# A change to a kernel

A Trainium2 kernel in raw Bass. Each change is traced through the code before it is run; then its result is given, and at the end why.

## The inputs

From the reference program:

~~~python
D_MODEL = 1024
BATCH = 1
SEQ = 512
DEPTH = 1
ATTN_HEADS = 8
ATTN_KV_HEADS = 2
ATTN_HEAD_DIM = 64
Q_PER_KV = ATTN_HEADS // ATTN_KV_HEADS
WINDOW = 128
ATTN_BLOCK = WINDOW
ATTN_WIDTH = ATTN_HEADS * ATTN_HEAD_DIM
KV_WIDTH = ATTN_KV_HEADS * ATTN_HEAD_DIM
HGRN_HEADS = 4
HGRN_KEY_DIM = 128
HGRN_VAL_DIM = 128
HGRN_WIDTH = HGRN_HEADS * HGRN_VAL_DIM
HGRN_KEY_WIDTH = HGRN_HEADS * HGRN_KEY_DIM
HGRN_CHUNK = 32
MIX_WIDTH = ATTN_WIDTH + HGRN_WIDTH
IN_SPLITS = [ATTN_WIDTH, KV_WIDTH, KV_WIDTH, HGRN_KEY_WIDTH, HGRN_KEY_WIDTH, HGRN_WIDTH, HGRN_WIDTH]
IN_WIDTH = sum(IN_SPLITS)
N_GROUPS = 4
EXPERTS_PER_GROUP = 8
N_EXPERTS = N_GROUPS * EXPERTS_PER_GROUP
TOP_K = 2
EXPERT_FF = D_MODEL // 4
NORM_EPS = 1e-6
NEG_INF = -1e30
CTX_LEN = 256
GRID_W = 64
SGU_WIDTH = 1024
SGU_GROUPS = 8
SGU_GROUP_DIM = SGU_WIDTH // SGU_GROUPS
CHUNK = 128
TINY_DIM = 64
ATTN_BLOCK_2 = 128
ROPE_BASE = 10000.0
NA_HEADS = 16
NA_HEAD_DIM = 32
NA_WIDTH = NA_HEADS * NA_HEAD_DIM
def setup_inputs(seed=0):
    out = dict(first_inputs(seed))
    for name, value in second_inputs(seed + 1).items():
        if name != "x":
            out[name + "_2"] = value
    return out
def setup_inputs(seed=0):
    import zlib
    import numpy as np
    out = dict(_drawn_inputs(seed))
    spreads = {}
    factors = {'ln1_pre': 2.955,
     'ln1_post': 3.207,
     'ln2_post': 13.303,
     'attn_out_norm': 3.31,
     'hgrn_lb': 8.0,
     'hgrn_out_norm': 3.701,
     'b_router_group': 8.0,
     'b_router_expert': 3.698,
     'b_in_2': 15.474,
     'sgu_ln_b_2': 82.647,
     'na_rpb_2': 29.793,
     'attn_sinks': 8.0,
     'ctx_2': 25.84,
     'b_ada_2': 3.023,
     'sgu_ln_g_2': 9.554,
     'sgu_b_s_2': 9.303,
     'c_ctx_2': 6.795,
     'tiny_w_o_2': 3.37,
     'b_router_2': 3.001}
    for name, (base, spread) in spreads.items():
        noise = np.random.default_rng([zlib.crc32(name.encode()), seed]).standard_normal(out[name].shape)
        drawn = base * np.exp(spread * noise) if base else spread * noise
        out[name] = __import__('jax').numpy.asarray(drawn.astype(out[name].dtype))
    for name, factor in factors.items():
        out[name] = (out[name] * factor).astype(out[name].dtype)
    return out
~~~

## The kernel

This version passes the check below. Parts that the changes do not touch are left out, as marked.

~~~python
import concourse.bass as bass
from concourse import mybir
from contextlib import ExitStack
F32 = mybir.dt.float32
F32R = mybir.dt.float32r
I32 = mybir.dt.int32
U32 = mybir.dt.uint32
ALU = mybir.AluOpType
ACT = mybir.ActivationFunctionType
AXX = mybir.AxisListType.X
EPS = 1e-6
NEG = -1e30
class Queue:
    def __init__(self, sem):
        self.sem, self.items, self.n = sem, [], 0
    def do(self, fn, *toks):
        self.n += 1
        self.items.append((fn, tuple(flat(toks)), self.sem, 1))
        return (self.sem, self.n)
    def load(self, fn, sem, *toks):
        self.items.append((fn, tuple(flat(toks)), sem, 16))
    def last(self):
        return (self.sem, self.n)
    def emit(self, eng, seen):
        for fn, toks, sem, inc in self.items:
# ... lines 26 to 29 left out
            fn().then_inc(sem, inc)
class Loop:
    def __init__(self, queues, count, limit, toks, mark, read, soft, lazy, ahead):
# ... lines 33 to 36 left out
        self.queues, self.count, self.limit, self.toks = queues, count, limit, tuple(flat(toks))
        self.index = None
        self.per = {}
        for q in queues:
            for _, _, sem, inc in q.items:
                self.per[id(sem)] = (sem, self.per.get(id(sem), (sem, 0))[1] + inc)
    def emit(self, eng, which, seen):
# ... lines 44 to 50 left out
        for _, toks, _, _ in items:
# ... lines 52 to 58 left out
        if items:
            with eng.If(n > 0):
                with eng.Fori(0, n) as i:
# ... lines 62 to 68 left out
                    for fn, toks, sem, inc in items:
# ... lines 70 to 75 left out
                        fn().then_inc(sem, inc)
# ... lines 77 to 90 left out
        self.ap, self.free = ap[:, :], None
# ... lines 92 to 94 left out
    def next(self):
        self.i += 1
        return self.banks[(self.i - 1) % len(self.banks)]
def build(nc, a, out):
    ctx = ExitStack()
    with ctx:
        def sem(name):
            return ctx.enter_context(nc.semaphore(name))
        phases = []
        def queues(tag):
            qs = [Queue(sem(f"s_{n}{tag}")) for n in ("pe", "act", "dve", "pool")] + [Queue(None)]
            return qs
        PE, AC, DV, PO, SP = queues("")
        phases.append([PE, AC, DV, PO, SP])
        pe, act, dve, pool, sp = nc.tensor, nc.scalar, nc.vector, nc.gpsimd, nc.sync
        def snap():
            return [q.last() for q in (PE, AC, DV, PO) if q.n]
# ... lines 112 to 114 left out
        psum = [Bank(ctx.enter_context(nc.psum_tensor(f"ps{i}", [128, 512], F32))) for i in range(8)]
# ... lines 116 to 122 left out
        def tensor_at(name, n, dt, word):
            return nc.alloc_sbuf_tensor_at(name, [128, n], dt, offset=A_AT + 4 * word)[:, :]
        def cut(ap, k):
            return ap.rearrange("p (a b) -> p a b", a=k)
        NS = 6
        ring = [mem(2048) for _ in range(NS)]
        ringsem = [sem(f"s_ring{i}") for i in range(NS + 6)]
        freed = [None] * (NS + 6)
        uses = [0] * (NS + 6)
        turn = list(range(NS))
        def stream(src, n=2048):
# ... lines 134 to 137 left out
            SP.load(lambda: sp.dma_start(dst, src), ringsem[i], freed[i])
# ... lines 139 to 144 left out
        def group(name, pairs):
            s = sem(name)
# ... lines 147 to 149 left out
        X = mem(4096)
        HT_AT = top[0]
        HT = mem(4096)
        ACC_AT = top[0]
        ACC = mem(4096)
        SCR_AT = top[0]
        SCR = mem(4096)
        GA = mem(1024)
# ... lines 158 to 160 left out
        ident = mem(128)
# ... lines 162 to 172 left out
        MOD1 = mem(48)
# ... lines 174 to 180 left out
        eidx = mem(65)
        iota128 = mem(128)
        W2 = mem(256)
        ones = mem(128)
        LOW = top[0]
        x3, ht3, acc3, scr3 = (cut(v, n) for v, n in ((X, 4), (HT, 8), (ACC, 4), (SCR, 4)))
        s_x = sem("s_xin")
# ... lines 188 to 194 left out
        def mm(pairs, outap, toks, start=True, stop=True, check=False):
# ... lines 196 to 201 left out
        def bc(ap, shape):
            return ap.broadcast_to(shape)
        allb = Turn(psum)
# ... lines 205 to 214 left out
        def mod_pair(layer, sec, half):
            src, MOD, bias, width = mod_of[layer]
# ... lines 217 to 250 left out
        def spread(layer, sec, G, toks):
            _, MOD, _, width = mod_of[layer]
            for c in range(8):
                col = MOD[:, (sec * 8 + c) * width:(sec * 8 + c) * width + 1]
                dd = DV.do(lambda c=c, col=col: dve.tensor_scalar(G[:, c * 128:(c + 1) * 128], ident, col, None, ALU.mult),
                           d_mod[layer, sec], toks)
            for half in range(2):
                b = allb.next()
                g = G[:, half * 512:(half + 1) * 512]
                d = mm([(ones, g)], b.ap, [dd, rowsem, b.free])
                b.free = last = DV.do(lambda g=g, b=b: dve.tensor_copy(g, b.ap), d)
            return last
        def row(name, k=128):
            return a[name].partition_broadcast(k)
        def rstd(ss, r, n, width, toks):
            d = DV.do(lambda: dve.tensor_scalar(r, ss, 1.0 / width, EPS, ALU.mult, ALU.add), *toks)
# ... lines 267 to 275 stand in the diff
            d = sumsq([xv[:, t, :] for t in range(nt)], xn[:, 0, :], ss, toks)
            d = rstd(ss, r, nt, 1024, [d])
            ds = [DV.do(lambda t=t: dve.tensor_scalar(xn[:, t, :], xv[:, t, :], r[:, t:t + 1], None, ALU.mult), d)
                  for t in range(nt)]
            for k in range(8):
                b = allb.next()
                for t in range(nt):
                    d = PE.do(lambda k=k, t=t, b=b: pe.transpose(b.ap[:, t * 128:(t + 1) * 128],
                                                               xn[:, t, k * 128:(k + 1) * 128], ident),
                              ds, b.free, g0)
                b.free = d = DV.do(lambda k=k, b=b: dve.tensor_scalar(
                    dst[:, k, :], b.ap[:, 0:nt * 128], G[:, k:k + 1], S[:, k:k + 1], ALU.mult, ALU.add), d, ttoks)
            return d
        def transposes(srcs, dst, n, toks, eng=AC):
            ds = []
            for k in range(n):
                b = allb.next()
                for t in range(4):
                    d = PE.do(lambda k=k, t=t, b=b: pe.transpose(b.ap[:, t * 128:(t + 1) * 128], srcs(t, k), ident),
                              toks, b.free)
                if eng is AC:
                    b.free = AC.do(lambda k=k, b=b: act.activation(dst[:, k, :], b.ap, ACT.Copy), d)
# ... lines 298 to 301 left out
        rowsem = group("s_rows", [
# ... lines 303 to 310 left out
        G1 = mem(8)
        d_g = scale_cols(MOD1, 1, ln1p, G1, 1, 0, d_m1)
        LOW = top[0] = (top[0] + 15) // 16 * 16
        d_ht = norm_T(x3, 4, acc3, G1, MOD1[:, 0:8], ht3, [t_x], [d_g])
# ... lines 315 to 317 left out
        s_z = sem("s_z")
# ... lines 319 to 336 left out
        KD = cut(HT[:, 0:2048], 4)
# ... lines 338 to 345 left out
        def tokm(w, lhs, t, c0, c1, o, b, toks, bias=None):
# ... lines 347 to 365 left out
        b.free = d_k = AC.do(lambda b=b: act.activation(KT, b.ap, ACT.Copy), d)
# ... lines 367 to 369 left out
        freed[slot] = d
        b.free = d_v = DV.do(lambda b=b: dve.tensor_copy(V, cut(b.ap, 4)), d)
# ... lines 372 to 416 left out
        for n in range(4):
            P = PP[n % 2]
# ... lines 419 to 421 left out
            ds = []
# ... lines 423 to 434 left out
            d = DV.do(lambda: dve.tensor_tensor(mx, mx, sinks, ALU.max), d, rowsem)
            d2 = DV.do(lambda: dve.tensor_tensor(es, sinks, mx, ALU.subtract), d)
            d = DV.do(lambda P=P, k0=k0, kw=kw: dve.tensor_tensor(
                P[:, :, k0:256], P[:, :, k0:256], bc(mx.unsqueeze(2), [128, 8, kw]), ALU.subtract), d)
            d2 = AC.do(lambda: act.activation(es, es, ACT.Exp), d2)
            d = AC.do(lambda P=P, k0=k0: act.activation(P[:, :, k0:256], P[:, :, k0:256], ACT.Exp), d)
            d3 = DV.do(lambda P=P, k0=k0: dve.tensor_reduce(ls, P[:, :, k0:256], AXX, ALU.add), d)
            d3 = DV.do(lambda: dve.tensor_tensor(ls, ls, es, ALU.add), d3, d2)
# ... lines 443 to 480 left out
        DC = small[:, 104:168].rearrange("p (h n) -> p h n", h=4)
# ... lines 482 to 489 left out
        for h in range(4):
            db.append(DV.do(lambda h=h: dve.tensor_tensor_scan(B3[:, h, :], scanm, LG[:, h, :], 0.0, ALU.mult, ALU.add),
                            dk, rowsem, attn_done))
            d = AC.do(lambda h=h: act.activation(E3[:, h, :], B3[:, h, :], ACT.Exp), db[h])
            d2 = AC.do(lambda h=h: act.activation(KD[:, h, :], B3[:, h, :], ACT.Exp, scale=-1.0), db[h])
            dq.append(DV.do(lambda h=h: dve.tensor_tensor(QH[:, h, :], QH[:, h, :], E3[:, h, :], ALU.mult), d, d_sig))
            d3 = DV.do(lambda h=h: dve.tensor_copy(DC[:, h, :], E3[:, h, 31:512:32]), d)
# ... lines 497 to 515 left out
        d_a = []
        for t in range(4):
# ... lines 518 to 521 left out
            b.free = DV.do(lambda t=t, b=b: dve.copy_predicated(cut(at3[:, t, :], 4), hm, cut(b.ap, 4)), d, dz, rowsem)
            d_a.append(b.free)
        ST = [cut(LG.rearrange("p a b -> p (a b)")[:, i * 512:(i + 1) * 512], 4) for i in range(3)]
# ... lines 525 to 531 left out
        for t in range(4):
# ... lines 533 to 536 left out
            for j in range(4):
# ... lines 538 to 546 left out
                if n:
                    S = ST[n % 2]
# ... lines 549 to 552 left out
                if n < 15:
                    S2 = ST[(n + 1) % 2]
# ... lines 555 to 565 left out
        for t in range(4):
            hv = cut(acc3[:, t, 512:1024], 4)
            junk = E3[:, t, :]
# ... lines 569 to 579 left out
        allb = Turn(psum)
# ... lines 581 to 584 left out
        s_lp = sem("s_lp")
        LP = LBR
        lpn = [0]
        def post_row(GA, name, d_ga, dst, toks):
            AC.load(lambda: act.dma_start(dst, row(name)), s_lp, toks)
# ... lines 590 to 592 left out
        mixT = transposes(lambda t, k: acc3[:, t, k * 128:(k + 1) * 128], ht3, 8, [hg_done])
        def proj_rows(src, nb, lhs, dsts, toks, fin):
            ds = []
            for i in range(nb):
                slot, w, t = stream(src[i])
                w = cut(w, 8)
                for tp in range(2):
                    b = allb.next()
                    for tt in range(2):
                        d = tokm(w, lhs, 2 * tp + tt, 0, 256, b.ap[:, tt * 256:(tt + 1) * 256], b, [t, toks])
                    b.free = fin(i, tp, b, d)
                    ds.append(b.free)
                freed[slot] = d
            return ds
        d = proj_rows(a["wout1"], 4, ht3, None, mixT, lambda i, tp, b, d: DV.do(
            lambda: dve.tensor_copy(scr3[:, 2 * tp:2 * tp + 2, i * 256:(i + 1) * 256], cut(b.ap, 2)), d, hg_done))
        def add_normed(src, GA, toks, g):
# ... lines 610 to 624 stand in the diff
                d = mm([(ht3[:, k, t * 128:(t + 1) * 128], cut(wr, 8)[:, k, :]) for k in range(8)],
# ... lines 626 to 631 stand in the diff
        gx = cut(take(32), 4)
        gi = cut(take(32).bitcast(U32), 4)
        gf = take(4)
        goh = cut(take(16), 4)
        gsum, gw = take(4), take(4)
        es8 = cut(take(32), 4)
        e8 = cut(take(32), 4)
        ei = cut(take(32).bitcast(U32), 4)
        ef = cut(take(8), 4)
        ez, eq = cut(take(32), 4), take(4)
        ew = cut(take(8), 4)
        es_ = take(4)
        we = cut(take(32), 4)
# ... lines 645 to 650 stand in the diff
        d = DV.do(lambda: dve.tensor_copy(g8[:, :, 0:4], lg[:, :, 0:4]), d, d2)
        for t in range(4):
            d2 = DV.do(lambda t=t: dve.max(gx[:, t, :], g8[:, t, :]), d)
            d2 = DV.do(lambda t=t: dve.max_index(gi[:, t, :], gx[:, t, :], g8[:, t, :]), d2)
        d3 = DV.do(lambda: dve.tensor_copy(gf, gi[:, :, 0]), d2)
        d3 = DV.do(lambda: dve.tensor_tensor(goh, bc(iotas[:, 0:4].unsqueeze(1), [128, 4, 4]),
                                             bc(gf.unsqueeze(2), [128, 4, 4]), ALU.is_equal), d3)
        d = DV.do(lambda: dve.tensor_tensor(g8[:, :, 0:4], lg[:, :, 0:4], bc(gx[:, :, 0:1], [128, 4, 4]), ALU.subtract), d2)
        d = AC.do(lambda: act.activation(g8[:, :, 0:4], g8[:, :, 0:4], ACT.Exp), d)
        d = DV.do(lambda: dve.tensor_reduce(gsum, g8[:, :, 0:4], AXX, ALU.add), d)
        d_gw = DV.do(lambda: dve.reciprocal(gw, gsum), d)
        d = d3
        for g in range(4):
            dst = es8 if g == 0 else w1o
            d = DV.do(lambda g=g, dst=dst: dve.tensor_tensor(dst, lg[:, :, 4 + 8 * g:12 + 8 * g],
                                                           bc(goh[:, :, g:g + 1], [128, 4, 8]), ALU.mult), d)
            if g:
                d = DV.do(lambda: dve.tensor_tensor(es8, es8, w1o, ALU.add), d)
        for t in range(4):
            d2 = DV.do(lambda t=t: dve.max(e8[:, t, :], es8[:, t, :]), d)
            d2 = DV.do(lambda t=t: dve.max_index(ei[:, t, :], e8[:, t, :], es8[:, t, :]), d2)
        d_ef = DV.do(lambda: dve.tensor_copy(ef, ei[:, :, 0:2]), d2)
        d = DV.do(lambda: dve.tensor_tensor(ez, e8, bc(e8[:, :, 0:1], [128, 4, 8]), ALU.subtract), d2)
# ... lines 674 to 676 left out
        d = DV.do(lambda: dve.tensor_tensor(ew, ez[:, :, 0:2], bc(eq.unsqueeze(2), [128, 4, 2]), ALU.mult), d)
# ... lines 678 to 691 left out
        w1v = cut(W1, 4)
        m1v = cut(M1, 4)
        for g in range(4):
            DV.do(lambda g=g: dve.tensor_tensor(m1v[:, :, 8 * g:8 * g + 8], we1, bc(goh[:, :, g:g + 1], [128, 4, 8]),
                                                ALU.mult), d)
            d_w = DV.do(lambda g=g: dve.tensor_tensor(w1v[:, :, 8 * g:8 * g + 8], we, bc(goh[:, :, g:g + 1], [128, 4, 8]),
                                                      ALU.mult), d)
        def moe(experts, toks, HID):
# ... lines 700 to 704 left out
            for e, (sg, su, sd, wcol, d_w) in enumerate(experts):
# ... lines 706 to 711 left out
                for j in range(2):
                    b1, b2 = bg.next(), bg.next()
                    d1 = feat(wg, j, ht3, 512, b1, [tg, toks])
                    d2 = feat(wu, j, ht3, 512, b2, [tu])
# ... lines 716 to 721 left out
                for t in range(4):
                    for half in range(2):
# ... lines 724 to 729 left out
                        elif wcol is None:
                            b.free = DV.do(lambda o=o, b=b: dve.tensor_tensor(o, b.ap, o, ALU.add), d, DV.last())
                        else:
                            b.free = DV.do(lambda o=o, b=b, w=wcol(t): dve.scalar_tensor_tensor(
                                o, b.ap, w, o, ALU.mult, ALU.add), d, d_w, DV.last())
                freed[sl_d] = d
                hfree[e % 2] = d
                first = False
            return snap()
        def hids(n):
            return [cut(mem(1024, n + 1024 * i), 2) for i in range(2)]
        at = LOW + 2600
        XB = [take(1024) for _ in range(2)]
        HB = [take(256) for _ in range(2)]
        TB = [take(256) for _ in range(2)]
        YB = [take(1024) for _ in range(2)]
        DSP = take(1800)
# ... lines 747 to 777 stand in the diff
                v = DSP[:, cursor[0]:cursor[0] + n]
                cursor[0] += n
                return v
            b = allb.next()
            for t in range(4):
                d = mm([(ones, Mk[:, u, :]) for u in range(t)] + [(ltri, Mk[:, t, :])], b.ap[:, t * E:(t + 1) * E],
                       [toks, rowsem, b.free])
            d = mm([(ones, Mk[:, t, :]) for t in range(4)], b.ap[:, 4 * E:5 * E], [])
            pos, cnt = cut(tk(4 * E), 4), tk(E)
            d1 = DV.do(lambda: dve.tensor_copy(pos, cut(b.ap[:, 0:4 * E], 4)), d, toks)
            b.free = d2 = DV.do(lambda: dve.tensor_copy(cnt, b.ap[:, 4 * E:5 * E]), d)
# ... lines 789 to 835 stand in the diff
        def number(P, I, bank, toks, free):
            d = mm([(P[:, t, :], TID[:, t, :]) for t in range(4)], bank.ap[:, 0:2], [toks, bank.free])
            bank.free = e = DV.do(lambda: dve.tensor_scalar(I, bank.ap[:, 0:1], 1024.0, None, ALU.add), d, free)
            return d, e
        def turn_rows(G, X, banks, toks, free):
            ds = []
            for i in range(2):
                b = banks.next()
                for c in range(4):
                    k = 4 * i + c
                    d = PE.do(lambda k=k, c=c, b=b: pe.transpose(b.ap[:, c * 128:(c + 1) * 128],
                                                                 G[:, k * 128:(k + 1) * 128], ident), toks, b.free)
                if i:
                    b.free = DV.do(lambda i=i, b=b: dve.tensor_copy(X[:, i * 512:(i + 1) * 512], b.ap), d, free)
                else:
                    b.free = AC.do(lambda i=i, b=b: act.activation(X[:, i * 512:(i + 1) * 512], b.ap, ACT.Copy), d, free)
                ds.append(b.free)
            return d, ds
        def gate_up(B, X, w, toks, H, bank, free):
            if B == 128:
                d = []
                for q in range(2):
                    d.append(mm([(X[:, k, :], w(k)) for k in range(4 * q, 4 * q + 4)], bank.ap, [toks[q], bank.free],
# ... lines 859 to 945 left out
        def experts(tag, E, B, D, H, gu, dn, Yd, toks):
            per = 128 // B
            U = E // per
            bx, bi, bg, bt, by = Turn(psum[0:2]), psum[2], Turn(psum[3:5]), psum[5], Turn(psum[6:8])
            for b in psum:
                b.free = snap()
            s_y = [sem(f"s_y{tag}{i}") for i in range(2)]
            s_x = [sem(f"s_x{tag}{i}") for i in range(NX)]
# ... lines 954 to 959 left out
            def stage_number(u):
                P, I, G = PB[u % 2], IDX[u % NX], XG[u % NX]
                pos = D["posm"][:, :, per * u:per * u + per]
                P4 = P.rearrange("p t (j s) -> p t j s", j=per)
                d = DV.do(lambda: dve.tensor_tensor(
                    P4, bc(iota128[:, 0:B].unsqueeze(1).unsqueeze(1), [128, 4, per, B]), bc(pos.unsqueeze(3), [128, 4, per, B]),
                    ALU.is_equal), D["d_posm"], rowsem, g[u - 2].pe_i if u >= 2 else toks)
# ... lines 967 to 974 left out
            def stage_gate(e):
# ... lines 976 to 978 left out
                X = cut(XB[e // per % 2], 8)[:, :, B * (e % per):B * (e % per) + B]
# ... lines 980 to 990 left out
            def stage_down(e):
# ... lines 992 to 999 left out
                f[e].y = ds
            def stage_out(e):
                i = e % 2
                for to, fr in static_out(YB[i], Yd[e]):
                    AC.load(lambda to=to, fr=fr: act.dma_start(to, fr), s_y[i], f[e].y)
                    ny[i] += 16
            dz = [PO.do(lambda G=G: pool.memset(G, 0.0), toks) for G in XG]
            for u in range(NX):
                stage_number(u)
            for i in range(NS, len(ring)):
                freed[i] = [freed[i], (s_x[0], 16)]
            stage_rows(0)
            for e in range(E + 2):
                if e < E:
                    stage_gate(e)
                if 0 <= e - 1 < E:
                    stage_turn(e - 1)
                if (e + 1) % per == 0:
                    u = (e + 1) // per
                    if u < U:
                        stage_rows(u)
                    if u + NX - 1 < U and u > 0:
                        stage_number(u + NX - 1)
                if 0 <= e - 1 < E:
# ... lines 1024 to 1029 stand in the diff
            s_w, s_yl, s_xl = [sem(f"s_w{tag}{i}") for i in range(3)], sem(f"s_yl{tag}"), sem(f"s_xl{tag}")
            P, X, H, T, Y = PB[0], XB[0], HB[0], TB[0], YB[0]
            w0, w1, w2 = ring[0], ring[1], ring[2]
            tab = D["tab"]
            held = {}
            def load(n, at):
                if n == 0:
                    held["e"] = sp.value_load(tab[0:1, at()], min_val=0, max_val=E - 1)
                e = held["e"]
                src = (gu[bass.ds(e, 1), 0], gu[bass.ds(e, 1), 1], dn[bass.ds(e, 1)])[n]
                src = src.rearrange("a p n -> (a p) n")
                return sp.dma_start((w0, w1, w2)[n], src)
            gs, S, S2 = D["gs"], D["s1"], D["s2"]
            def slots(toks):
                d = DV.do(lambda: dve.tensor_scalar(S, gs, 0.0, None, ALU.is_ge), toks)
                d2 = DV.do(lambda: dve.tensor_scalar(S2, gs, float(B), None, ALU.is_lt), toks)
                d = DV.do(lambda: dve.tensor_tensor(S, S, S2, ALU.mult), d, d2)
                d = DV.do(lambda: dve.scalar_tensor_tensor(S, gs, 1.0, S, ALU.add, ALU.mult), d)
                d = DV.do(lambda: dve.tensor_reduce(S2[:, :, 0], S, AXX, ALU.max), d)
                d = DV.do(lambda: dve.tensor_scalar(S2[:, :, 0], S2[:, :, 0], -1.0, None, ALU.add), d)
                d = DV.do(lambda: dve.tensor_tensor(P, bc(iota128.unsqueeze(1), [128, 4, 128]), bc(S2[:, :, 0:1], [128, 4, 128]),
                                                    ALU.is_equal), d)
                return DV.do(lambda: dve.tensor_scalar(gs, gs, -float(B), None, ALU.add), d)
# ... lines 1053 to 1060 left out
            PE, AC, DV, PO, SP = qs = queues(tag + "l")
            for b in psum:
                b.free = None
            d, d_x = turn_rows(XG[0], X, Turn(psum[0:2]), (s_xl, 16), None)
            d_p = slots(None)
            X = cut(X, 8)[:, :, 0:B]
            c0, c1 = cut(w0, 4), cut(w1, 4)
            d_g, d_h = gate_up(B, X, lambda k: (c0 if k < 4 else c1)[:, k % 4, :], [[(s_w[0], 16), d_x[0]], [(s_w[1], 16), d_x[1]]],
# ... lines 1069 to 1071 left out
            d_d, ds = down(B, T, cut(w2, 2), [(s_w[2], 16), d_t], Y, Turn(psum[6:8]), (s_yl, 0))
# ... lines 1073 to 1080 left out
            loop = [Loop(qs, D["nov"][0:1, 0:1], O, [toks, D["d_tab"]], sem(f"s_mark{tag}"), sem(f"s_read{tag}"), [s_xl], [s_yl] + s_w, s_w + [s_xl])]
            phases.append(loop[0])
            PE, AC, DV, PO, SP = queues(tag + "m")
            phases.append([PE, AC, DV, PO, SP])
            for b in psum:
                b.free = None
            turn[:] = range(NS)
            for i in range(NS):
                freed[i] = None
        def combine(tag, K, D, Yd, first, d_w):
            rows = Yd.rearrange("a s d -> (a s) d")
            s_c = [sem(f"s_c{tag}{i}") for i in range(4)]
            last = [None] * 4
            n = 0
            for t in range(4):
                for k in range(K):
                    i = n % 4
                    PO.load(lambda i=i, t=t, k=k: pool.indirect_dma_start(
                        CB_[i], None, rows, bass.IndirectOffsetOnAxis(ap=D["gi"][:, t, k:k + 1], axis=0)),
                        s_c[i], last[i], D["d_gi"])
                    tok = (s_c[i], 16 * (n // 4 + 1))
                    w = D["w8"][:, t, k:k + 1]
                    if first and k == 0:
                        last[i] = DV.do(lambda i=i, t=t, w=w: dve.tensor_scalar(acc3[:, t, :], CB_[i], w, None, ALU.mult), tok, d_w)
                    else:
# ... lines 1106 to 1117 stand in the diff
        d = combine("a", 2, D1, Y1, True, None)
        allb = Turn(psum)
        d_x = add_normed(acc3, GA, [d], d_ga2)
        for b in psum:
            b.free = snap()
        allb = Turn(psum)
        two = snap()
        at = LOW
        m2 = MOD2.rearrange("p (s j) -> p s j", j=2)
        G2, G2c, S2c, S2 = take(8), take(8), take(8), take(8)
        d_g = scale_cols(MOD2, 1, nmix, G2, 2, 0, d_m2)
        d_gc = scale_cols(MOD2, 1, nmix, G2c, 2, 1, d_m2)
        d_s0 = DV.do(lambda: dve.tensor_copy(S2, m2[:, 0:8, 0]), d_m2)
        d_s1 = DV.do(lambda: dve.tensor_copy(S2c, m2[:, 0:8, 1]), d_m2)
        UT = cut(take(4096), 8)
        HC_AT = at
        HC = cut(take(2048), 8)
        TT_AT = at
        TT = cut(take(768), 4)
        TTC = cut(take(128), 2)
        TQ, TK, TKC = take(512), take(512), take(256)
# ... lines 1139 to 1145 stand in the diff
        BIN = take(1728)
        GB = cut(SCR[:, 0:2048], 2)
        WSQ = cut(SCR[:, 2048:3072], 8)
        TWO = SCR[:, 3072:4096]
        BSR = take(1024)
        s_l2 = sem("s_l2")
        late = [(BIN[0:1, 0:1216], a["bin_row"][:, 0:1216]), (BIN[0:1, 1216:1728], a["bin_row"][:, 1216:1728]),
                (GB[:, 0, :], row("sgu_g")), (GB[:, 1, :], row("sgu_b")), (WSQ, a["sgu_w"]), (TWO[0:64, :], a["tiny_w"]),
                (BSR[0:1, :], a["bs_row"])]
        after = snap()
        for dst, src in late:
            AC.load(lambda d=dst, r=src: act.dma_start(d, r), s_l2, after)
# ... lines 1158 to 1160 left out
        for i in range(4):
            slot, w, t = stream(win[i])
            w = cut(w, 8)
            for j in range(2):
                c = 2 * i + j
                b = allb.next()
                d = feat(w, j, ht3, 512, b, [t, d_ht])
                b.free = AC.do(lambda c=c, b=b: act.activation(UT[:, c, :], b.ap, ACT.Gelu, bias=binc[:, c:c + 1]), d, two)
                d_u.append(b.free)
            freed[slot] = d
        for i in range(4):
            slot, w, t = stream(win[4 + i])
            w = cut(w, 8)
            for tp in range(2):
                b = allb.next()
                for tt in range(2):
                    d = tokm(w, ht3, 2 * tp + tt, 0, 256, b.ap[:, tt * 256:(tt + 1) * 256], b, [t, t_l2, rowsem],
# ... lines 1178 to 1184 left out
        b2 = []
# ... lines 1186 to 1193 left out
        b.free = d_tkc = AC.do(lambda b=b: act.activation(TKC[0:64, :], b.ap[0:64, 0:256], ACT.Identity, bias=binc[0:64, 45:46]), d)
# ... lines 1195 to 1197 left out
        b.free = d_tvc = DV.do(lambda b=b: dve.tensor_copy(TTC, cut(b.ap[:, 0:128], 2)), d)
        freed[slot] = d
# ... lines 1200 to 1209 left out
        for q in range(2):
# ... lines 1211 to 1213 left out
            d = DV.do(lambda x=x1: dve.tensor_tensor(tmpr, x, cs, ALU.mult), d_tt, rowsem, d_r, two)
            d2 = DV.do(lambda x=x2: dve.tensor_tensor(tmps, x, sn, ALU.mult), d_tt)
            d = DV.do(lambda o=o1: dve.tensor_tensor(o, tmpr, tmps, ALU.subtract), d, d2)
            d3 = DV.do(lambda x=x2: dve.tensor_tensor(tmpr, x, cs, ALU.mult), d)
            d4 = DV.do(lambda x=x1: dve.tensor_tensor(tmps, x, sn, ALU.mult), d)
# ... lines 1219 to 1228 left out
        s1, mu, s2, r2 = (sv[:, 4 * i:4 * i + 4] for i in range(4))
# ... lines 1230 to 1232 left out
        ds = []
        for t in range(4):
            d1 = DV.do(lambda t=t: dve.tensor_scalar(VN[:, t, :], VN[:, t, :], mu[:, t:t + 1], None, ALU.subtract), d)
# ... lines 1236 to 1239 left out
        for t in range(4):
            d1 = DV.do(lambda t=t: dve.scalar_tensor_tensor(VN[:, t, :], VN[:, t, :], r2[:, t:t + 1], GB[:, 0, :],
# ... lines 1242 to 1245 left out
        for half in range(2):
# ... lines 1247 to 1253 left out
        def attn(items):
# ... lines 1255 to 1263 left out
            for i in range(N + 2):
                if i < N:
                    l, rl_, rc, scale, bias, _, _, _, toks, _ = items[i]
                    P = PBUF[i % 3]
                    st = stat[i % 3]
                    b1, b2 = sb.next(), sb.next()
                    d1 = mm([(l, rl_)], b1.ap, [toks, b1.free])
                    d2 = mm([(l, rc)], b2.ap[:, 0:256], [toks, b2.free])
# ... lines 1272 to 1284 left out
                if 1 <= i <= N:
                    k = i - 1
                    P = PBUF[k % 3]
                    T = PTB[k % 2]
                    b1, b2 = tb.next(), tb.next()
# ... lines 1290 to 1298 left out
                if i >= 2:
                    k = i - 2
                    _, _, _, _, _, v, wd, o, toks, done = items[k]
                    T = PTB[k % 2]
# ... lines 1303 to 1318 left out
        allb = Turn(psum)
# ... lines 1320 to 1323 left out
        b.free = d_to = DV.do(lambda b=b: dve.tensor_copy(TQ[0:64, :], b.ap[0:64, :]), dd)
        d_oa = []
        for g in range(8):
            b = allb.next()
            mm([(ones[0:1, :], bc(BSR[0:1, g * 128:(g + 1) * 128].unsqueeze(1), [1, 4, 128]))], cut(b.ap, 4),
               [t_l2, rowsem, b.free], stop=False, check=True)
# ... lines 1330 to 1337 left out
        NK = cut(ACC[:, 2048:4096], 4)
        NV = cut(SCR[:, 0:2048], 4)
        NKC = cut(SCR[:, 2048:3072], 4)
# ... lines 1341 to 1361 left out
        for i in range(2):
            slot, w, t = stream(win[13 + i])
            w = cut(w, 8)
            for tp in range(3):
                src = ht3 if tp < 2 else HC
# ... lines 1367 to 1374 left out
        s_nb = [sem(f"s_nb{i}") for i in range(4)]
# ... lines 1376 to 1378 left out
        OBT = NQ
# ... lines 1380 to 1393 left out
        def na_scores(i):
# ... lines 1395 to 1399 left out
            b1, b2 = sb.next(), sb.next()
            q = QZ[:, r, t * 128:(t + 1) * 128]
            d1 = mm([(q, NK[:, c, :])], b1.ap, [d_qz[h], d_n, b1.free])
            d2 = mm([(q, NKC[:, c, :])], b2.ap[:, 0:256], [b2.free])
# ... lines 1404 to 1417 left out
        def na_turn(i):
            P, T = PBUF[i % 3], PT8[i % 8]
            b1, b2 = tb.next(), tb.next()
# ... lines 1421 to 1457 left out
        allb = Turn(psum)
# ... lines 1459 to 1462 left out
        for i in range(4):
# ... lines 1464 to 1468 left out
            for j in range(2):
                c = 2 * i + j
                js = slice(j * 128, (j + 1) * 128)
                b3, b4, b1, b2 = (allb.next() for _ in range(4))
# ... lines 1473 to 1475 left out
                d4 = feat(wgb, j, ht3, 512, b4, [tgb])
                p4 = AC.do(lambda b4=b4, c=c: act.activation(SG[1], b4.ap, ACT.Sigmoid, bias=binc[:, 24 + c:25 + c]), d4, d_mt[-1:])
                b4.free = p4
                d1 = mm([(wa[:, k, js], UT[:, k, :]) for k in range(8)], b1.ap, [ta, d_oa, b1.free])
                d2 = mm([(wb[:, k, js], OBT[:, k, :]) for k in range(4)], b2.ap, [tb_, d_obt, b2.free])
                b1.free = d3 = DV.do(lambda b1=b1: dve.tensor_tensor(SG[0], SG[0], b1.ap, ALU.mult), d1, p3)
                b2.free = dd = DV.do(lambda b2=b2: dve.tensor_tensor(SG[1], SG[1], b2.ap, ALU.mult), d2, p4)
                d_mt.append(DV.do(lambda c=c: dve.tensor_tensor(MT[:, c, :], SG[0], SG[1], ALU.add), d3, dd, na_done))
            freed[s3_], freed[s4_], freed[s1_], freed[s2_] = d, d4, d1, d2
        GMX, GFF = (mem(1024, free_at + 1024 * n) for n in range(2))
        d_gm = spread(1, 2, GMX, na_done)
        d_gf = spread(1, 5, GFF, na_done)
        def addx(i, tp, b, d):
            o = acc3[:, 2 * tp:2 * tp + 2, i * 256:(i + 1) * 256]
            xx = x3[:, 2 * tp:2 * tp + 2, i * 256:(i + 1) * 256]
            g = bc(GMX[:, i * 256:(i + 1) * 256].unsqueeze(1), [128, 2, 256])
            d = DV.do(lambda: dve.tensor_tensor(o, cut(b.ap, 2), g, ALU.mult), d, d_gm, d_mt, snap() if i + tp == 0 else None)
            DV.do(lambda: dve.tensor_tensor(xx, xx, o, ALU.add), d)
            return d
        proj_rows(a["wout2"], 4, MT, None, d_mt, addx)
        d_x = DV.last()
        d_g = scale_cols(MOD2, 4, nffn, G2, 2, 0, d_m2)
        d_s0 = DV.do(lambda: dve.tensor_copy(S2, m2[:, 24:32, 0]), d_m2)
        d_ht = norm_T(x3, 4, scr3, G2, S2, ht3, [d_x, snap()], [d_g, d_s0])
        fence = snap()
        at = LOW + 64
        sc, bi, rp, mk, m2k = (cut(take(256), 4) for _ in range(5))
        t8 = cut(take(32), 4)
# ... lines 1504 to 1509 stand in the diff
            d = DV.do(lambda t=t: dve.max(t8[:, t, :], bi[:, t, :]), d_b, fence)
            d = DV.do(lambda t=t: dve.match_replace(rp[:, t, :], t8[:, t, :], bi[:, t, :], -3.0e38), d)
        d = DV.do(lambda: dve.tensor_tensor(mk, bi, rp, ALU.not_equal), d)
        d = DV.do(lambda: dve.tensor_copy(m2k, mk), d)
        d = DV.do(lambda: dve.tensor_tensor(mk, mk, sc, ALU.mult), d)
        d2 = DV.do(lambda: dve.tensor_reduce(ws, mk, AXX, ALU.add), d)
# ... lines 1516 to 1526 stand in the diff
        d = combine("b", 8, D2, Y2, False, None)
        FN = HC.rearrange("p a b -> p (a b)")[:, 0:1024]
        s_fn = sem("s_fn")
        AC.load(lambda: act.dma_start(FN, row("final_g")), s_fn, d)
        for t in range(4):
            d1 = DV.do(lambda t=t: dve.tensor_tensor(acc3[:, t, :], acc3[:, t, :], GFF, ALU.mult), d, d_gf)
            d1 = DV.do(lambda t=t: dve.tensor_tensor(x3[:, t, :], x3[:, t, :], acc3[:, t, :], ALU.add), d1)
        ss, r = small[:, 0:4], small[:, 4:8]
        dd = sumsq([x3[:, t, :] for t in range(4)], YB[0], ss, [d1, d])
        dd = rstd(ss, r, 4, 1024, [dd])
        s_out = sem("s_out")
        ov = out.rearrange("(t p) d -> p t d", p=128)
        for t in range(4):
            d1 = DV.do(lambda t=t: dve.scalar_tensor_tensor(x3[:, t, :], x3[:, t, :], r[:, t:t + 1], FN, ALU.mult, ALU.mult),
                       dd, (s_fn, 16))
            SP.load(lambda t=t: sp.dma_start(ov[:, t, :], x3[:, t, :]), s_out, d1)
# ... lines 1543 to 1566 left out
def _lay(i):
# ... lines 1568 to 1603 left out
    pos = np.stack([tt // 64, tt % 64], -1).astype(f)
# ... lines 1605 to 1658 left out
    nb = np.full((16, 2, 64, 16, 64), f(NEG), f)
# ... lines 1660 to 1677 left out
~~~

## The check

Each version is built for the chip and then run in the instruction-level simulator with its race detector on. The run must end, and the outputs must be finite and agree with the reference within bounds. A version can fail by a data race, a semaphore race, a deadlock, NaN or inf, wrong values, a read of memory that it has not written, or a refusal by the build. The simulator fills memory that was never written with NaN and refuses most reads of bytes that still belong to an earlier tile.

## Change 1, to the kernel above

~~~diff
--- before.py
+++ after.py
@@ -267,9 +267,10 @@
             d = AC.do(lambda: act.activation(r, r, ACT.Sqrt), d)
             return DV.do(lambda: dve.reciprocal(r, r), d)
         def sumsq(views, junk, ss, toks, junktok=None):
+            each = toks if len(toks) == len(views) else [toks] * len(views)
             for i, v in enumerate(views):
                 d = AC.do(lambda v=v, i=i: act.activation(junk, v, ACT.Square, accum_out=ss[:, i:i + 1]),
-                          toks, junktok, AC.last() if i else None)
+                          each[i], junktok, AC.last() if i else None)
             return d
         def norm_T(xv, nt, xn, G, S, dst, toks, ttoks):
             ss, r = small[:, 0:nt], small[:, 4:4 + nt]
@@ -610,15 +611,19 @@
             ss, r = small[:, 0:4], small[:, 4:8]
             dd = sumsq([src[:, t, :] for t in range(4)], HT[:, 0:1024], ss, toks, snap())
             dd = rstd(ss, r, 4, 1024, [dd])
+            ds = []
             for t in range(4):
                 d1 = DV.do(lambda t=t: dve.scalar_tensor_tensor(src[:, t, :], src[:, t, :], r[:, t:t + 1], GA,
                                                                 ALU.mult, ALU.mult), dd, g)
-                d1 = DV.do(lambda t=t: dve.tensor_tensor(x3[:, t, :], x3[:, t, :], src[:, t, :], ALU.add), d1)
-            return d1
+                ds.append(DV.do(lambda t=t: dve.tensor_tensor(x3[:, t, :], x3[:, t, :], src[:, t, :], ALU.add), d1))
+            return ds
         d_x1 = add_normed(scr3, GA, d, d_ga1)
         d_ga2 = post_row(GA, "ln2_post", spread(0, 5, GA, d_x1), LP, d_x1)
         d_g = scale_cols(MOD1, 4, ln2p, G1, 1, 0, d_m1)
-        d_ht = norm_T(x3, 4, scr3, G1, MOD1[:, 24:32], ht3, [d_x1], [d_g])
+        d_ht = norm_T(x3, 4, scr3, G1, MOD1[:, 24:32], ht3, d_x1, [d_g])
+        H1 = nc.dram_tensor("h_rows1", (512, 1024), F32, kind="Internal").ap()
+        H2 = nc.dram_tensor("h_rows2", (512, 1024), F32, kind="Internal").ap()
+        TID = tensor_at("tid", 8, F32R, LOW + 16272).rearrange("p (t j) -> p t j", t=4)
         def router(wr, n, br, dst, toks):
             b = allb.next()
             for t in range(4):
@@ -626,6 +631,23 @@
                        b.ap[:, t * n:(t + 1) * n], [toks, rowsem, b.free])
             b.free = None
             return b, d
+        def token_major(H, name, toks):
+            s = sem(name)
+            for t in range(4):
+                ds = []
+                for half in range(2):
+                    b = allb.next()
+                    for c in range(4):
+                        d = PE.do(lambda t=t, c=c, half=half, b=b: pe.transpose(
+                            b.ap[:, c * 128:(c + 1) * 128], ht3[:, 4 * half + c, t * 128:(t + 1) * 128], ident), toks, b.free)
+                    o = scr3[:, t, half * 512:(half + 1) * 512]
+                    b.free = AC.do(lambda b=b, o=o: act.activation(o, b.ap, ACT.Copy), d, toks)
+                    ds.append(b.free)
+                SP.load(lambda t=t: sp.dma_start(H[t * 128:(t + 1) * 128, :], scr3[:, t, :]), s, ds)
+            for t in range(4):
+                d = DV.do(lambda t=t: dve.tensor_scalar(TID[:, t, :], bc(eidx[:, 64:65], [128, 2]), 128.0 * t - 1024.0, None, ALU.add),
+                          toks, rowsem)
+            return [d, (s, 64)]
         at = LOW + 1024
         lg = cut(take(144), 4)
         g8 = cut(take(32), 4)
@@ -645,6 +667,7 @@
         w1o = cut(take(32), 4)
         we1 = cut(take(32), 4)
         b, d = router(wr1, 36, br1, lg, d_ht)
+        d_hs = token_major(H1, "s_hr1", [d_ht])
         b.free = d = DV.do(lambda b=b: dve.tensor_tensor(lg, cut(b.ap[:, 0:144], 4), bc(br1.unsqueeze(1), [128, 4, 36]), ALU.add),
                            d, snap())
         d2 = DV.do(lambda: dve.memset(g8, -3.0e38), snap())
@@ -747,31 +770,10 @@
         XG = [mem(1024, LOW + 13200 + 1024 * i) for i in range(3)] + [mem(1024, SCR_AT + 2048 + 1024 * i) for i in range(2)]
         NX = len(XG)
         IDX = [mem(1, LOW + 16288 + i).bitcast(I32) for i in range(NX)]
-        TID = tensor_at("tid", 8, F32R, LOW + 16272).rearrange("p (t j) -> p t j", t=4)
         PB = tensor_at("pb", 1024, F32R, LOW + 16304)
         PB = [cut(PB[:, 512 * i:512 * i + 512], 4) for i in range(2)]
         CB_ = [mem(1024, SCR_AT + 1024 * i) for i in range(4)]
-        def token_major(H, name, toks):
-            s = sem(name)
-            for t in range(4):
-                ds = []
-                for half in range(2):
-                    b = allb.next()
-                    for c in range(4):
-                        d = PE.do(lambda t=t, c=c, half=half, b=b: pe.transpose(
-                            b.ap[:, c * 128:(c + 1) * 128], ht3[:, 4 * half + c, t * 128:(t + 1) * 128], ident), toks, b.free)
-                    o = scr3[:, t, half * 512:(half + 1) * 512]
-                    if half:
-                        b.free = AC.do(lambda b=b, o=o: act.activation(o, b.ap, ACT.Copy), d, toks)
-                    else:
-                        b.free = DV.do(lambda b=b, o=o: dve.tensor_copy(o, b.ap), d, toks)
-                    ds.append(b.free)
-                SP.load(lambda t=t: sp.dma_start(H[t * 128:(t + 1) * 128, :], scr3[:, t, :]), s, ds)
-            for t in range(4):
-                d = DV.do(lambda t=t: dve.tensor_scalar(TID[:, t, :], bc(eidx[:, 64:65], [128, 2]), 128.0 * t - 1024.0, None, ALU.add),
-                          toks, rowsem)
-            return [d, (s, 64)]
-        def dispatch(E, B, Mk, Wd, toks):
+        def dispatch(E, B, Mk, Wd, K, toks):
             o = {}
             cursor = [0]
             def tk(n):
@@ -789,47 +791,48 @@
             pm = cut(tk(4 * E), 4)
             d3 = DV.do(lambda: dve.scalar_tensor_tensor(pm, pos, 1.0, Mk, ALU.add, ALU.mult), d1)
             o["posm"], o["d_posm"] = pm, DV.do(lambda: dve.tensor_scalar(pm, pm, -1.0, None, ALU.add), d3)
-            nb, ce, aa, junk = tk(E), tk(E), tk(E), tk(E)
-            d = DV.do(lambda: dve.tensor_scalar(nb, cnt, float(B), None, ALU.is_gt), d2)
-            for m in range(2, 512 // B):
-                d = DV.do(lambda m=m: dve.scalar_tensor_tensor(nb, cnt, float(m * B), nb, ALU.is_gt, ALU.add), d)
             if B == 128:
                 big = tk(E).bitcast(I32)
                 o["big"], o["d_big"] = big, DV.do(lambda: dve.tensor_scalar(big, cnt, 64.0, None, ALU.is_gt), d2)
-            d_ce = d = DV.do(lambda: dve.tensor_tensor_scan(ce, ones[:, 0:E], nb, 0.0, ALU.mult, ALU.add), d)
-            d = DV.do(lambda: dve.tensor_tensor(aa, ce, nb, ALU.subtract), d)
-            d = DV.do(lambda: dve.tensor_tensor(aa, aa, eidx[:, 0:E], ALU.subtract), d)
-            d_a = DV.do(lambda: dve.tensor_scalar(aa, aa, float(E - 1), None, ALU.add), d)
-            G = cut(tk(4 * E), 4)
-            d = DV.do(lambda: dve.tensor_scalar(G, pos, float(B), None, ALU.is_ge), d1)
-            d = DV.do(lambda: dve.tensor_tensor(G, G, bc(aa.unsqueeze(1), [128, 4, E]), ALU.mult), d, d_a)
-            d = DV.do(lambda: dve.tensor_tensor(G, G, bc(eidx[:, 0:E].unsqueeze(1), [128, 4, E]), ALU.add), d)
-            d = DV.do(lambda: dve.scalar_tensor_tensor(G, G, float(B), pos, ALU.mult, ALU.add), d)
-            d = DV.do(lambda: dve.scalar_tensor_tensor(G, G, 1.0, Mk, ALU.add, ALU.mult), d)
-            d = DV.do(lambda: dve.tensor_scalar(G, G, -1.0, None, ALU.add), d)
-            g8, w8 = cut(tk(32), 4), cut(tk(32), 4)
-            gi = cut(tk(32).bitcast(I32), 4)
-            gs = cut(tk(32), 4)
-            o["s1"], o["s2"] = cut(tk(32), 4), cut(tk(32), 4)
-            for t in range(4):
-                d1 = DV.do(lambda t=t: dve.max(g8[:, t, :], G[:, t, :]), d)
-            d2 = DV.do(lambda: dve.tensor_copy(gi, g8), d1)
-            o["gs"], o["d_gs"] = gs, DV.do(lambda: dve.tensor_scalar(gs, g8, -float(E * B), None, ALU.add), d1)
-            oe, tab, nov = tk(1), tk(128).bitcast(I32), tk(1).bitcast(I32)
-            d = DV.do(lambda: dve.tensor_scalar(junk, ce, eidx[:, 64:65], None, ALU.is_le, ALU.add, accum_out=oe), d_ce)
-            b2 = allb.next()
-            d = PE.do(lambda: pe.transpose(b2.ap[0:1, 0:128], oe, ident), d, b2.free)
-            b2.free = d3 = DV.do(lambda: dve.tensor_scalar(tab[0:1, :], b2.ap[0:1, 0:128], float(E - 1), None, ALU.min), d)
-            d4 = DV.do(lambda: dve.tensor_copy(nov[0:1, :], ce[0:1, E - 1:E]), d_ce)
-            o["tab"], o["nov"], o["d_tab"] = tab, nov, [d3, d4]
-            def weights(K):
+            def rest(bank):
+                d1, d2 = d_pos, d_cnt
+                nb, ce, aa, junk = tk(E), tk(E), tk(E), tk(E)
+                d = DV.do(lambda: dve.tensor_scalar(nb, cnt, float(B), None, ALU.is_gt), d2)
+                for m in range(2, 512 // B):
+                    d = DV.do(lambda m=m: dve.scalar_tensor_tensor(nb, cnt, float(m * B), nb, ALU.is_gt, ALU.add), d)
+                d_ce = d = DV.do(lambda: dve.tensor_tensor_scan(ce, ones[:, 0:E], nb, 0.0, ALU.mult, ALU.add), d)
+                d = DV.do(lambda: dve.tensor_tensor(aa, ce, nb, ALU.subtract), d)
+                d = DV.do(lambda: dve.tensor_tensor(aa, aa, eidx[:, 0:E], ALU.subtract), d)
+                d_a = DV.do(lambda: dve.tensor_scalar(aa, aa, float(E - 1), None, ALU.add), d)
+                G = cut(tk(4 * E), 4)
+                d = DV.do(lambda: dve.tensor_scalar(G, pos, float(B), None, ALU.is_ge), d1)
+                d = DV.do(lambda: dve.tensor_tensor(G, G, bc(aa.unsqueeze(1), [128, 4, E]), ALU.mult), d, d_a)
+                d = DV.do(lambda: dve.tensor_tensor(G, G, bc(eidx[:, 0:E].unsqueeze(1), [128, 4, E]), ALU.add), d)
+                d = DV.do(lambda: dve.scalar_tensor_tensor(G, G, float(B), pos, ALU.mult, ALU.add), d)
+                d = DV.do(lambda: dve.scalar_tensor_tensor(G, G, 1.0, Mk, ALU.add, ALU.mult), d)
+                d = DV.do(lambda: dve.tensor_scalar(G, G, -1.0, None, ALU.add), d)
+                g8, w8 = cut(tk(32), 4), cut(tk(32), 4)
+                gi = cut(tk(32).bitcast(I32), 4)
+                gs = cut(tk(32), 4)
+                o["s1"], o["s2"] = cut(tk(32), 4), cut(tk(32), 4)
+                for t in range(4):
+                    d1 = DV.do(lambda t=t: dve.max(g8[:, t, :], G[:, t, :]), d)
+                d2 = DV.do(lambda: dve.tensor_copy(gi, g8), d1)
+                o["gs"], o["d_gs"] = gs, DV.do(lambda: dve.tensor_scalar(gs, g8, -float(E * B), None, ALU.add), d1)
+                oe, tab, nov = tk(1), tk(128).bitcast(I32), tk(1).bitcast(I32)
+                d = DV.do(lambda: dve.tensor_scalar(junk, ce, eidx[:, 64:65], None, ALU.is_le, ALU.add, accum_out=oe), d_ce)
+                b2 = bank
+                d = PE.do(lambda: pe.transpose(b2.ap[0:1, 0:128], oe, ident), d, b2.free)
+                b2.free = d3 = DV.do(lambda: dve.tensor_scalar(tab[0:1, :], b2.ap[0:1, 0:128], float(E - 1), None, ALU.min), d)
+                d4 = DV.do(lambda: dve.tensor_copy(nov[0:1, :], ce[0:1, E - 1:E]), d_ce)
+                o["tab"], o["nov"], o["d_tab"] = tab, nov, [d3, d4]
                 for t in range(4):
                     for k in range(K):
-                        d = DV.do(lambda t=t, k=k: dve.scalar_tensor_tensor(
+                        DV.do(lambda t=t, k=k: dve.scalar_tensor_tensor(
                             junk, G[:, t, :], g8[:, t, k:k + 1], Wd[:, t, :], ALU.is_equal, ALU.mult,
                             accum_out=w8[:, t, k:k + 1]), d1, DV.last())
-                return d
-            o["weights"], o["gi"], o["w8"], o["d_gi"] = weights, gi, w8, d2
+                o["gi"], o["w8"], o["d_gi"] = gi, w8, d2
+            o["rest"], d_pos, d_cnt = rest, d1, d2
             return o
         class Front:
             pass
@@ -1024,6 +1027,8 @@
                     stage_down(e - 1)
                 if 0 <= e - 2 < E:
                     stage_out(e - 2)
+                if e == 0:
+                    D["rest"](bi)
             return [(s_y[i], ny[i]) for i in range(2)]
         def further(tag, E, B, K, O, D, Hd, gu, dn, Yd, toks):
             nonlocal PE, AC, DV, PO, SP
@@ -1106,12 +1111,10 @@
                         last[i] = DV.do(lambda i=i, t=t, w=w: dve.scalar_tensor_tensor(
                             acc3[:, t, :], CB_[i], w, acc3[:, t, :], ALU.mult, ALU.add), tok, d_w, DV.last())
                     n += 1
+            for i in range(NS):
+                freed[i] = [(s_c[j], 16 * (n // 4)) for j in range(4)]
             return DV.last()
-        H1 = nc.dram_tensor("h_rows1", (512, 1024), F32, kind="Internal").ap()
-        H2 = nc.dram_tensor("h_rows2", (512, 1024), F32, kind="Internal").ap()
-        d_hs = token_major(H1, "s_hr1", [d_ht, snap()])
-        D1 = dispatch(32, 64, m1v, w1v, [d_w, snap()])
-        d_w8 = D1["weights"](2)
+        D1 = dispatch(32, 64, m1v, w1v, 2, [d_w, snap()])
         widen([HT_AT, HT_AT + 2048, SCR_AT, ACC_AT, ACC_AT + 2048], [d_hs, snap()])
         d_y = experts("a", 32, 64, D1, H1, a["egu1"], a["ed1"], Y1, [d_hs, t_z, snap()])
         further("a", 32, 64, 2, 15, D1, H1, a["egu1"], a["ed1"], Y1, [d_y, snap()])
@@ -1139,7 +1142,7 @@
         s_cx = sem("s_cx")
         CXT = cut(ACC[:, 0:2048], 2)
         AC.load(lambda: act.dma_start(CXT, a["ctx"].rearrange("(t p) d -> p t d", p=128)), s_cx, two)
-        d_ht = norm_T(x3, 4, scr3, G2, S2, ht3, [d_x], [d_g, d_s0])
+        d_ht = norm_T(x3, 4, scr3, G2, S2, ht3, d_x, [d_g, d_s0])
         d_hc = norm_T(CXT, 2, scr3, G2c, S2c, HC, [(s_cx, 16), snap()], [d_gc, d_s1, two])
         VN = acc3
         BIN_AT = at
@@ -1504,6 +1507,7 @@
         ws = take(4)
         w2v = cut(W2, 4)
         b, d = router(wr2, 64, br2, None, d_ht)
+        d_hs = token_major(H2, "s_hr2", [d_ht, fence])
         b.free = d = AC.do(lambda b=b: act.activation(sc, cut(b.ap[:, 0:256], 4), ACT.Sigmoid), d, fence)
         d_b = DV.do(lambda: dve.tensor_tensor(bi, sc, bc(br2.unsqueeze(1), [128, 4, 64]), ALU.add), d, fence)
         for t in range(4):
@@ -1516,11 +1520,9 @@
         d2 = DV.do(lambda: dve.reciprocal(ws, ws), d2)
         d2 = DV.do(lambda: dve.tensor_scalar(ws, ws, 2.5, None, ALU.mult), d2)
         d_w = DV.do(lambda: dve.tensor_tensor(w2v, mk, bc(ws.unsqueeze(2), [128, 4, 64]), ALU.mult), d2)
-        d_hs = token_major(H2, "s_hr2", [d_ht, fence, snap()])
         d_sh = moe([(a["sg2"][0], a["su2"][0], a["sd2"][0], None, None)], [d_ht], hids(LOW + 64 + 2500))
         allb = Turn(psum)
-        D2 = dispatch(64, 128, m2k, w2v, [d_w, d_sh])
-        d_w8 = D2["weights"](8)
+        D2 = dispatch(64, 128, m2k, w2v, 8, [d_w, d_sh])
         widen([HT_AT, HT_AT + 2048, SCR_AT], [d_hs, d_sh, snap()])
         d_y = experts("b", 64, 128, D2, H2, a["egu2"], a["ed2"], Y2, [d_hs, d_sh, snap()])
         further("b", 64, 128, 8, 31, D2, H2, a["egu2"], a["ed2"], Y2, [d_y, snap()])
~~~

### Trace

1. Hunks in order.
 - sumsq: `each` picks one token per view when `len(toks) == len(views)`.
 - add_normed returns a list of four tokens; norm_T for layer 1's FFN takes `d_x1` bare.
 - H1, H2, TID and token_major move up. Both half copies now go to AC (`scr3`, `allb` banks).
 - token_major(H1) is called right after router wr1.
 - dispatch gains K, and its tail becomes `rest(bank)`, called as `D["rest"](bi)` at e == 0.
 - combine sets `freed[0..5]` to the `s_c` counts.
 - The layer 2 norm_T takes `d_x` bare.
 - token_major(H2) moves to just after router wr2.

2. Who else meets the new test in sumsq? Its printed callers:
 - `norm_T(x3, 4, acc3, ..., [t_x], ...)`: 1 against 4 views.
 - add_normed(scr3): `d` is proj_rows' list, 4 slots times 2 = 8 tokens against 4, so each view gets all of them.
 - add_normed(acc3, GA, [d]): 1 against 4.
 - `[d_x, snap()]` in the second FFN norm: 2 against 4.
 - The final `[d1, d]`: 2 against 4.
 - `norm_T(CXT, 2, scr3, G2c, S2c, HC, [(s_cx, 16), snap()], ...)`: nt = 2, so 2 views and 2 toks. This one is equal, although its entries are not one per view.

3. Intended uses first. In `norm_T(x3, 4, scr3, ..., d_x1, [d_g])`, view 0's Square, which writes junk `xn[:, 0, :]` = scr3[:, 0, :], has d_x1[0] as its only token. scr3 is also add_normed's `src`. d_x1[0] is the DV add that reads src[:, 0, :], and later DV adds read rows 1 to 3, which junk does not touch. Views 1 to 3 wait on their own tokens and on AC.last(). The xn row writes wait on rstd, which follows the Square of view 3, hence d_x1[3]. This is ordered.

4. The CXT call: `each[0] = (s_cx, 16)` and `each[1] = snap()`. Square i = 0 waits on s_cx ≥ 16, with `junktok` None and no AC.last() since i is 0. It writes scr3[:, 0, :]. Does anything else order it against the preceding `norm_T(x3, 4, scr3, G2, S2, ht3, d_x, ...)`? That call writes xn[:, t, :] = scr3 rows with DV tensor_scalar after rstd's reciprocal. PE then transposes `xn[:, t, k*128:...]` for k = 0..7.

5. What does s_cx imply? `AC.load(lambda: act.dma_start(CXT, ...), s_cx, two)` waits on `two`, taken before scale_cols and norm_T. So s_cx reaching 16 says nothing of that norm_T. What does AC's own order imply? AC's preceding work there is four Squares and the Sqrt in rstd. The Sqrt waits on DV's scaling of ss, but DV's reciprocal and the four xn writes come after the Sqrt. So AC can pass from the Sqrt straight into Square i = 0 while DV writes scr3[:, 0, :] and PE reads it. The TRN architecture page of the Trainium skill says engines run in parallel unless a semaphore stands between them. No semaphore does: a write-write conflict with DV and a write-read conflict with PE are unordered. Before the change, every view had snap(), whose PE and DV tokens covered all of this. The second Square has snap(), but the first does not. This is a data race on SBUF scr3 row 0, 1024 words.

6. Next, banks in token_major. Router takes one bank b, then sets `b.free = None` and returns it. `allb = Turn(psum)` has eight banks. token_major draws 4 × 2 = 8: with b at index r, the draws are r+1, r+2, ..., r+7, r. The first trip (t=0, half=0) uses r+1; a middle one (t=1, half=1) uses r+4; the last (t=3, half=1) uses r, the router's own bank. Its transposes wait on d_ht and on free None, so nothing holds them for the logits' reader.

7. Is that a race or an ordered overwrite? The lg add is queued later, with `d, snap()`; snap() now includes PE.last() and AC.last() after token_major. So DV reads after the four transposes have filled all 512 columns. lg becomes token-major h values of rows 384 to 511 plus bias. At wr2, the Sigmoid follows the eighth AC copy on the AC queue, and that copy waited on the transposes into r, so it too reads h rather than logits. These accesses are ordered, the values finite, the routing wrong: certain wrong values, but visible only when the outputs are compared.

8. Would the wrong routing hang or go out of bounds earlier? Top-2 picks still give 1024 assignments over 32 experts. Overflow blocks of 64 number at most 15, matching O = 15. For layer 2, 4096 assignments with blocks of 128 give at most 31, matching O = 31. The loops stay in bounds.

9. Does token_major overwrite scr3 too early at the first site? AC copies wait on d_ht, norm_T's last DV evacuation, which follows the last PE transpose of xn on in-order PE. Closed. TID's new early write, at LOW+16272, also waits on d_ht and rowsem; other users of those words before it are partly left out.

10. `rest(bi)`: psum[2] carries number()'s output; `b2.free` is bank.free, left by the last number(), and the transpose waits on it. `b2.free = d3` protects the next number(). gi, w8, gs, tab are read in further and combine, both queued later. The transpose of oe waits on its accumulating DV op. cnt and pos are kept by d_pos, d_cnt, assigned before rest runs. Closed.

11. combine's `freed`: n = 8 gives 16·2 = 32 per s_c for K=2; K=8 gives n = 32, 16·8 = 128. These match four semaphores with n/4 loads each.

12. Forecast. Two faults are present. The CXT norm's first Square is missing its snap() wait, so AC's write of scr3 row 0 is unordered with DV's write and PE's reads on every build; the race detector meets it during the run. The router bank overwrite spoils values earlier in the program but shows only in the final comparison. The race is therefore expected to be reported first, with wrong values the next likeliest report.

Verdict before the run: it fails with a data race (chance of passing: 2 in 100).

### Result

The version failed with a data race.

~~~text
RaceCondition: Single-core race (core 0)
WRITE(arena_49) without proper synchronization with prior op WRITE(arena_49) which is Activation instruction #272, but this WRITE is only synchronized with Activation instructions through #271.
Prior Instruction I-11566 : ACT Activation wait:S[s_cx]>=16 out=[dt.float32@arena_49_set+24576:[[53000, 128], [1, 1024]], dt.float32@arena_49_set+33562:[[53000, 128], [1, 1]]] in=[dt.float32@arena_49_set+20480:[[53000, 128], [1, 1024]], 0, 1, 0] func=ActivationFunctionType.Square  update:S[s_actam]++1
Current Instruction I-14373 : DVE TensorScalarPtr wait:S[s_dveam]>=24 out=[dt.float32@arena_49_set+24576:[[53000, 128], [1, 1024]]] in=[dt.float32@arena_49_set+12288:[[53000, 128], [1, 1024]], dt.float32@arena_49_set+33566:[[53000, 128], [1, 1]]] op0=AluOpType.mult reverse0=False op1=AluOpType.bypass reverse1=False apply_transpose=False is_tensor_scalar_addr=False is_scalar_tensor_tensor=False is_tensor_tensor_scan=False negate_second_output=False  update:S[s_dveam]++1
~~~

## Trying a fix

Steps 4 and 5 found it: the message's Square waits only for s_cx >= 16 and writes `xn[:, 0, :]` at 24576, which the earlier norm's DVE multiply also writes. The patch also mends the router bank of steps 6 and 7, at both calls.

~~~diff
--- before.py
+++ after.py
@@ -668,7 +668,7 @@
         we1 = cut(take(32), 4)
         b, d = router(wr1, 36, br1, lg, d_ht)
-        d_hs = token_major(H1, "s_hr1", [d_ht])
         b.free = d = DV.do(lambda b=b: dve.tensor_tensor(lg, cut(b.ap[:, 0:144], 4), bc(br1.unsqueeze(1), [128, 4, 36]), ALU.add),
                            d, snap())
+        d_hs = token_major(H1, "s_hr1", [d_ht])
         d2 = DV.do(lambda: dve.memset(g8, -3.0e38), snap())
         d = DV.do(lambda: dve.tensor_copy(g8[:, :, 0:4], lg[:, :, 0:4]), d, d2)
@@ -1144,5 +1144,5 @@
         AC.load(lambda: act.dma_start(CXT, a["ctx"].rearrange("(t p) d -> p t d", p=128)), s_cx, two)
         d_ht = norm_T(x3, 4, scr3, G2, S2, ht3, d_x, [d_g, d_s0])
-        d_hc = norm_T(CXT, 2, scr3, G2c, S2c, HC, [(s_cx, 16), snap()], [d_gc, d_s1, two])
+        d_hc = norm_T(CXT, 2, scr3, G2c, S2c, HC, [[(s_cx, 16), snap()]], [d_gc, d_s1, two])
         VN = acc3
         BIN_AT = at
@@ -1508,6 +1508,6 @@
         w2v = cut(W2, 4)
         b, d = router(wr2, 64, br2, None, d_ht)
+        b.free = d = AC.do(lambda b=b: act.activation(sc, cut(b.ap[:, 0:256], 4), ACT.Sigmoid), d, fence)
         d_hs = token_major(H2, "s_hr2", [d_ht, fence])
-        b.free = d = AC.do(lambda b=b: act.activation(sc, cut(b.ap[:, 0:256], 4), ACT.Sigmoid), d, fence)
         d_b = DV.do(lambda: dve.tensor_tensor(bi, sc, bc(br2.unsqueeze(1), [128, 4, 64]), ALU.add), d, fence)
         for t in range(4):
~~~

The nested list has length 1 against two views, so both Squares wait for s_cx and for snap(). With the logits' reader queued first, `b.free` holds its token and the eighth draw of token_major waits for it. No count or space changes. What remains is risk in parts of the change that left-out lines touch, such as the early TID write, the shared bank of `rest` and the waits set in combine. Chance of passing: 86 in 100.

The patched version passed the check.

The run confirms that the race is gone and the outputs agree within bounds; it was not run on a chip and tested no hunk alone. The patch cures both faults: the nested list restores each Square's waits, and the logits' reader now comes before `token_major`. It gives up queueing the transposes ahead of that reader. An explicit per-view argument to `sumsq` would remove the length test itself.

## Why change 1 failed

`each = toks if len(toks) == len(views) else [toks] * len(views)` tells "one token per view" from "tokens for all views" by length alone. Before the change every view received every entry, so `snap()` protected row 0.

Values in a bank may be overwritten only after their last reader; in `token_major` that order comes from the reader's token in `free`. `router` leaves None there, so the logits' reader must be queued and its token stored before the eighth further draw; before the change it was.

A chip could be harmed: the Trainium skill's architecture page says engines run in parallel and synchronize only through semaphores, so junk squares can replace the row before PE transposes it.

The trace in hindsight. The forecast of a data race was right. Step 5 decided it, after step 2 noticed that the context call has 2 views and 2 tokens. The PE read conflict that step 5 adds is not in the message. Recounted: the eighth bank draw returns to the router's bank, 15 and 31 overflow blocks are the true maxima, and `s_c` ends at 32 and 128. Steps 9 and 10 lean partly on left-out users of those words and of the bank; the patched version passed with those lines in place. The second fault, steps 6 and 7, follows from the code, but no run shows its effect: the race ended the first run before the outputs were compared, and the patched version has neither fault.

To carry over. When a helper starts to choose between shared and per-item waits by the length of a list, count every existing caller's list against its items; a caller whose counts happen to match silently loses waits.
